# A change to a kernel

A Trainium2 kernel in raw Bass. Each change is traced through the code before it is run; then its result is given, and at the end why.

## The inputs

From the reference program:

~~~python
D_MODEL = 1024
BATCH = 1
SEQ = 128
DEPTH = 1
DEC_BATCH = 1
DEC_SEQ = 512
PAST_LEN = 256
GRID_W = 64
HG_WIDTH = D_MODEL // 2
HG_DK = 128
HG_HEADS = HG_WIDTH // HG_DK
HG_DV = HG_WIDTH // HG_HEADS
HY_WIDTH = D_MODEL - HG_WIDTH
N_IN = 5 * HG_WIDTH + 3 * HY_WIDTH
CHUNK = 64
CONV_W = 3
D_FF = 2816
HY_BANDS = 16
HY_EMB = 1 + 2 * HY_BANDS
HY_ORDER = 64
HY_TARGET = 1e-2
HY_FAST = 0.3
HY_SLOW = 1.5
EPS = 1e-6
kernel_name = "hybrid_hgrn2_hyena_diffusion_step"
F32 = jnp.float32
_drawn_inputs = setup_inputs
def setup_inputs(seed: int = 0) -> dict:
    key = jax.random.key(seed)
    ks = jax.random.split(key, 32)
    n = lambda k, s, sc: jax.random.normal(k, s, F32) * sc
    D = D_MODEL
    return {
        "x_prompt": n(ks[0], (BATCH, SEQ, D), 1.0),
        "x_sample": n(ks[1], (DEC_BATCH, DEC_SEQ, D), 1.0),
        "state_hgrn": n(ks[2], (DEC_BATCH, DEPTH, 2, HG_HEADS, HG_DK, HG_DV), 0.5),
        "c": n(ks[3], (DEC_BATCH, D), 1.0),
        "c_ctx": n(ks[4], (D,), 1.0),
        "w_in": n(ks[5], (DEPTH, D, N_IN), D ** -0.5),
        "w_out": n(ks[6], (DEPTH, D, D), D ** -0.5),
        "ada_w": n(ks[7], (DEPTH, D, 6 * D), 0.5 * D ** -0.5),
        "ada_b": n(ks[8], (DEPTH, 6 * D), 0.02),
        "norm1_w": 1.0 + n(ks[9], (DEPTH, D), 0.05),
        "norm2_w": 1.0 + n(ks[10], (DEPTH, D), 0.05),
        "hg_lb_fwd": n(ks[11], (DEPTH, HG_WIDTH), 1.0),
        "hg_lb_bwd": n(ks[12], (DEPTH, HG_WIDTH), 1.0),
        "hg_norm_w": 1.0 + n(ks[13], (DEPTH, HG_WIDTH), 0.05),
        "hy_conv_w": n(ks[14], (DEPTH, CONV_W, 3 * HY_WIDTH), 0.6),
        "hy_w1": n(ks[15], (DEPTH, HY_EMB, HY_ORDER), HY_EMB ** -0.5),
        "hy_b1": n(ks[16], (DEPTH, HY_ORDER), 0.1),
        "hy_freq1": 1.0 + n(ks[17], (DEPTH, HY_ORDER), 0.05),
        "hy_w2": n(ks[18], (DEPTH, HY_ORDER, HY_ORDER), HY_ORDER ** -0.5),
        "hy_b2": n(ks[19], (DEPTH, HY_ORDER), 0.1),
        "hy_freq2": 1.0 + n(ks[20], (DEPTH, HY_ORDER), 0.05),
        "hy_w3": n(ks[21], (DEPTH, HY_ORDER, 2 * HY_WIDTH), HY_ORDER ** -0.5),
        "hy_d": n(ks[22], (DEPTH, HY_WIDTH), 1.0),
        "hy_norm_w": 1.0 + n(ks[23], (DEPTH, HY_WIDTH), 0.05),
        "ffn_w_up": n(ks[24], (DEPTH, D, 2 * D_FF), D ** -0.5),
        "ffn_conv_w": n(ks[25], (DEPTH, CONV_W, 2 * D_FF), 0.6),
        "ffn_w_down": n(ks[26], (DEPTH, D_FF, D), D_FF ** -0.5),
        "final_norm_w": 1.0 + n(ks[27], (D,), 0.05),
    }
def setup_inputs(seed=0):
    import zlib
    import numpy as np
    out = dict(_drawn_inputs(seed))
    spreads = {}
    factors = {'state_hgrn': 8.0,
     'norm2_w': 4.025,
     'hg_norm_w': 8.0,
     'hy_b1': 8.0,
     'hy_freq1': 8.0,
     'hy_b2': 7.586,
     'hy_freq2': 8.0,
     'hy_norm_w': 5.827}
    for name, (base, spread) in spreads.items():
        noise = np.random.default_rng([zlib.crc32(name.encode()), seed]).standard_normal(out[name].shape)
        drawn = base * np.exp(spread * noise) if base else spread * noise
        out[name] = __import__('jax').numpy.asarray(drawn.astype(out[name].dtype))
    for name, factor in factors.items():
        out[name] = (out[name] * factor).astype(out[name].dtype)
    return out
~~~

## The kernel

This version passes the check below. Parts that the changes do not touch are left out, as marked.

~~~python
import math
from contextlib import ExitStack
import numpy as np
import concourse.bass as bass
from concourse import mybir
F32 = mybir.dt.float32
F32R = mybir.dt.float32r
U32 = mybir.dt.uint32
U8 = mybir.dt.uint8
ALU = mybir.AluOpType
ACT = mybir.ActivationFunctionType
AX = mybir.AxisListType
P = 128
D = 1024
KD = D // P
TS, TP = 512, 128
T = TS + TP
NT = T // P
# ... lines 19 to 25 left out
HEADS = 4
HW = 512
NC = HW // P
# ... lines 29 to 32 left out
LEVELS = 7
EPS = 1e-6
SCALE = P ** -0.5
# ... lines 36 to 40 left out
SPLITS = 4
# ... lines 42 to 44 left out
for _name, _n in (("c", KD), ("c_ctx", KD), ("norm1", KD), ("norm2", KD), ("ada_b", 6 * KD),
                  ("lb_f", NC), ("lb_b", NC), ("hg_norm", NC), ("hy_d", NC), ("hy_norm", NC),
                  ("hy_conv", 3 * 3 * NC), ("ffn_conv", 3 * 2 * NF),
                  ("b1", 1), ("fr1", 1), ("b2", 1), ("fr2", 1)):
    VEC[_name] = _at
# ... lines 50 to 61 stand in the diff
    if kind == "hy":
        return 5 * HW + (i % 3) * HW + (i // 3) * P
    return {"q": 0, "ff": 1, "fb": 2, "g": 4}[kind] * HW + i * P
FINE = (8, 9)
ADA_BLOCKS = (0, 1, 2, 3, 4, 5, 6, 7, 10, 11)
MIXED = 4 * len(FINE)
ADA1, IV, PROJ, ADA2, WOUT, ADA3 = 8, 4, MIXED - 4 + (len(TILES) - MIXED + 4) // 2, 8, 4, 4
SLOT_IV = ADA1
SLOT_PROJ = SLOT_IV + IV
# ... lines 71 to 77 left out
for _f0, _nf in ROUNDS:
    _counts = [RAW] * _nf + 2 * [min(4, _nf - f) // 2 for f in range(0, _nf, 4)]
    for _n in _counts:
# ... lines 81 to 87 stand in the diff
WOUT_UNITS = [(half, n, p) for half in range(2) for n in range(2) for p in range(2)]
def ffn_halves(r):
# ... lines 90 to 100 stand in the diff
        half, n2, p = WOUT_UNITS[n - UNIT_WOUT]
        return SLOT_WOUT + 2 * n2 + half, p
    return FFN_UNITS[n - UNIT_FFN]
ADA_ORDER = (0, 1, 2, 3, 4, 5, 8, 9, 6, 7, 10, 11)
ADA_EARLY = 4
PIECES = 4
def ada_source(e, q):
    b = ADA_ORDER[e]
    if b in FINE:
# ... lines 110 to 117 stand in the diff
LEAD = 3
# ... lines 119 to 127 stand in the diff
                out += [("ada", e, 2 * j), ("ada", e, 2 * j + 1)]
    return out + [("weight", n) for n in range(UNIT_WOUT + LEAD, NU)]
STREAM = stream()
PLACE = {item: r for r, item in enumerate(STREAM)}
assert len(PLACE) == len(STREAM) == NU + PIECES * len(ADA_ORDER)
def unit_last():
    out, plain, down = [], 0, 0
    def token_major(pairs, name, value):
        nonlocal plain
        for _ in range(pairs - 1):
# ... lines 138 to 145 stand in the diff
    for r, (_, nf) in enumerate(ROUNDS):
        order = ffn_halves(r)
        out.extend(("half_made", made + order.index((u, 1)) + 1) for u in range(2 * nf))
        made += len(order)
        for _ in range(2):
            down += NT
            token_major(nf // 2, "down_made", down)
# ... lines 153 to 155 left out
def constants():
# ... lines 157 to 159 left out
    c["masks"] = np.stack([((i >> (l + 1)) == (j >> (l + 1))) & ((i >> l) != (j >> l))
# ... lines 161 to 189 left out
def ap(t, offset, dims):
    base = t[:]
    return bass.AP(tensor=base.tensor, offset=offset, ap=[base.ap[0], *[list(d) for d in dims]])
def build(nc, io):
# ... lines 194 to 197 left out
    def sem(name):
        if name not in sems:
            sems[name] = ctx.enter_context(nc.semaphore(name))
        return sems[name]
    with ctx:
# ... lines 203 to 205 left out
        h_hi = sb(ctx, "h_hi", [KD, T], F32R)
        h_lo = sb(ctx, "h_lo", [KD, T], F32R)
# ... lines 208 to 247 left out
        vtok = sb(heads_v, "vtok", [NT, HW])
# ... lines 249 to 251 left out
        ut = sb(turned, "ut", [NT, HW])
# ... lines 253 to 258 left out
        masks = sb(hg, "masks", [LEVELS, P], U8)
        KK = sb(hg, "KK", [2, T])
        kc = sb(hg, "kc", [2, T])
        qs = sb(hg, "qs", [T])
# ... lines 263 to 265 left out
        kdiag = kc[:, 1, :]
        scores = sb(hg, "scores", [T])
# ... lines 268 to 274 left out
        hy = ExitStack()
        tab = sb(hy, "tab", [2 * 2 * 2 * 2 * P])
        ptab = sb(hy, "ptab", [2, 2, TP])
        U = sb(hy, "U", [2, 2, 2, HW])
        Up = sb(hy, "Up", [2, HW])
# ... lines 280 to 284 left out
        grow1 = sb(hy, "grow1", [2, D])
        hy.close()
# ... lines 287 to 301 left out
        ps = ctx.enter_context(nc.psum_tensor("ps", [P, 8, 512], F32))
# ... lines 303 to 305 left out
        def banks(b, n=T, off=0):
            return ap(ps, b * 512 + off, [(1, n)])
        def linker(eng, own):
            count = {}
            def link(ins, name=None):
                name = name or own
                count[name] = count.get(name, 0) + 1
                ins.then_inc(sem(name), 1)
                eng.wait_ge(sem(name), count[name])
# ... lines 315 to 319 left out
        def unit_free(eng, n):
            name, value = UNIT_LAST[n]
# ... lines 322 to 330 stand in the diff
        def ada_buffer(e):
            if e >= ADA_EARLY:
# ... lines 333 to 347 stand in the diff
        def y_parts(i):
            return (slice(0, 1), slice(1, 2)) if i == NT - 1 else (slice(0, 2),)
# ... lines 350 to 353 left out
        def _(eng):
# ... lines 355 to 382 left out
            load(ptab_k[:, :, :], io["ptab"][:, 0], "ld_ktab")
# ... lines 384 to 390 left out
            eng.wait_ge(sem("state_stored"), 16 * HEADS)
        @block.gpsimd
        def _(eng):
# ... lines 394 to 398 left out
            def gate_out(which):
                eng.wait_ge(sem("mod_ready"), ADA_ORDER.index(5 + 6 * which) + 1)
# ... lines 401 to 404 left out
            eng.wait_ge(sem("h_split"), KD)
# ... lines 406 to 412 left out
            eng.wait_ge(sem("head_steps"), (HEADS - 1) * STEPS + KTURN + 1)
            eng.wait_ge(sem("scores_taken"), HEADS * 8)
            load(tab[:, :].rearrange("p (a b c d) -> p a b c d", a=2, b=2, c=2), io["utab"], "ld_tab")
            store_state(HEADS - 1)
            eng.wait_ge(sem("head_steps"), HEADS * STEPS)
            load(ptab[:, :, :, :], io["ptab"][:, 1:3], "ld_ptab")
            eng.wait_ge(sem("udft"), 4)
# ... lines 420 to 429 left out
        def _(eng):
            link = linker(eng, "act_own")
            A = nc.scalar.activation
            def split_hi(n):
                if n >= NU:
                    return
                src = arrived(eng, ("weight", n))
                if n >= SPLITS:
                    unit_free(eng, n - SPLITS)
                A(w_hi[:, n % SPLITS, :], src, ACT.Copy).then_inc(sem("hi_ready"), 1)
            def spread(src, pad, half, name):
                if half == 0:
                    A(pad[:, 1:1 + 5 * PADROW].rearrange("p (r c) -> p r c", c=PADROW)[:, :, 0:GRID],
                      src.rearrange("p (r c) -> p r c", c=GRID), ACT.Copy).then_inc(sem(name), 1)
                else:
                    A(pad[:, 1 + 5 * PADROW:1 + PADS].rearrange("p (r c) -> p r c", c=PADROW)[:, :, 0:GRID],
                      src[:, 0:3 * GRID].rearrange("p (r c) -> p r c", c=GRID), ACT.Copy)
                    A(pad[:, 1 + PADS:1 + CONV], src[:, 3 * GRID:HT], ACT.Copy).then_inc(sem(name), 1)
            def ada_row(e):
                eng.wait_ge(sem("ada_used"), 2 * e + 2)
                behind = 1 if e >= ADA_EARLY else 2
                if e >= behind:
                    eng.wait_ge(sem("ada_cols"), e + 1 - behind)
                A(ada_buffer(e), ps[:, ADA_BANK[e], :], ACT.Copy).then_inc(sem("ada_row"), 1)
# ... lines 454 to 469 left out
            A(silu_c[:, :, 1], v("c_ctx", 0, KD), ACT.Silu).then_inc(sem("silu_c"), 1)
# ... lines 471 to 497 left out
            split_hi(0)
            split_hi(1)
            eng.wait_ge(sem("gain_ready"), 1)
            def take_odd(n):
                cs = n % 2
# ... lines 503 to 505 left out
                A(part[:, cs, :], ps[:, 4 + 2 * cs + 1, :], ACT.Copy).then_inc(sem("kodd"), 1)
            for k in range(KD):
                modulate(k)
                if k == 4:
# ... lines 510 to 521 stand in the diff
                    if j:
                        eng.wait_ge(sem("head_steps"), h * STEPS + j)
                    A(kc[:, j % 2, :], ap(KK, 0, [(2 << j, T >> (j + 1)), (T + (1 << j), 2), (1, 1 << j)]),
# ... lines 525 to 531 stand in the diff
                    A(o_hg[:, h, :], banks(6), ACT.Square).then_inc(sem("osq_ready"), 1)
                if j == NORM:
                    eng.wait_ge(sem("head_steps"), h * STEPS + NORM + 1)
                    A(o_hg[:, h, :], banks(4), ACT.Sqrt, scale=1.0 / P, bias=eps[:, :]).then_inc(sem("rms_ready"), 1)
# ... lines 536 to 542 stand in the diff
                src = ps[:, half_bank(n), 0:HT]
                for unit in ahead(n):
                    split_hi(unit)
                if n in ADA_TURN:
                    ada_row(ADA_TURN[n])
                eng.wait_ge(sem("half_made"), n + 1)
                if kind == "q":
                    if i:
                        eng.wait_ge(sem("head_steps"), (i - 1) * STEPS + DIAG + 1)
                    A(qs[:, c0:c0 + HT], src, ACT.Silu).then_inc(sem("half_free"), 1)
                elif kind == "g":
                    if i:
                        eng.wait_ge(sem("heads_done"), i)
                    A(gs[:, c0:c0 + HT], src, ACT.Silu).then_inc(sem("half_free"), 1)
                elif kind in ("ff", "fb"):
                    d = int(kind == "ff")
                    if i:
                        eng.wait_ge(sem("scores_taken"), (i - 1) * 8 + 8)
                        eng.wait_ge(sem("head_steps"), (i - 1) * STEPS + KTURN + 1)
                    A(TT[0][:, d * T + c0:d * T + c0 + HT], src, ACT.Sigmoid)
                    A(KK[:, 1 - d, c0:c0 + HT], src, ACT.Sigmoid, scale=-1.0).then_inc(sem("half_free"), 1)
                else:
                    at = HY_TILES.index(i)
                    if at < 2:
                        eng.wait_ge(sem("pad_zero"), 1)
                    else:
                        eng.wait_ge(sem("hy_conv"), at - 1)
# ... lines 570 to 578 stand in the diff
                for cs in range(2):
                    n = 2 * m + cs
                    eng.wait_ge(sem("udft"), n + 1)
                    if m:
                        eng.wait_ge(sem("uspec_ready"), n - 1)
                    A(prod[:, cs, 0, :], ps[:, UDFT_BANKS[m][2 * cs + 1], :], ACT.Copy).then_inc(sem("uodd"), 1)
# ... lines 585 to 591 stand in the diff
                    A(x1[:, n, i, :], ps[:, HG_BANKS[(n * NT + i) % 2], :], ACT.Copy).then_inc(sem("raw_taken"), 1)
                for k in range(2):
                    split_hi(UNIT_WOUT + 4 + 2 * n + k)
            for c in range(NC):
# ... lines 596 to 598 left out
                A(ap(zc, 0, [(1, 2), (GRID, ROWS), (2, GRID // 2)]),
                  ps[:, Z_BANKS[c % 2][0], :].rearrange("p (e r c) -> p e r c", e=2, r=ROWS), ACT.Copy,
                  scale=knorm[:, 1, c:c + 1]).then_inc(sem("z_taken"), 1)
                eng.wait_ge(sem("zp_made"), c + 1)
                A(zc[:, TS:T], ps[:, Z_BANKS[c % 2][1], 0:TP], ACT.Copy,
# ... lines 604 to 610 left out
            A(rhy[:, 1, :], rhy[:, 0, :], ACT.Sqrt, scale=1.0 / HW, bias=eps[:, :]).then_inc(sem("rms_ready"), 1)
# ... lines 612 to 614 left out
            def scale_tile(i):
# ... lines 616 to 618 left out
                A(xn[:, i % 2, :].rearrange("p (n c) -> p n c", c=HW), x1[:, :, i, :], ACT.Copy,
                  scale=stat[:, 1, 1, i:i + 1]).then_inc(sem("xn_ready"), 1)
            def modulate_tile(i):
                s = int(i == NT - 1)
                if i >= 2:
                    eng.wait_ge(sem("h_split"), KD + i - 1)
                for k in range(KD // 2 if i in SHARED else KD):
                    if k % 4 == 0:
                        eng.wait_ge(sem("x_turned"), 2 * i + k // 4 + 1)
                    last = A(hf2[:, i % 2, k * P:(k + 1) * P], ps[:, TURN_BANKS[i] + k // 4, k % 4 * P:(k % 4 + 1) * P],
                             ACT.Identity, scale=gain[:, 1, k, s:s + 1], bias=mod[:, 3 * KD + k, s:s + 1])
                last.then_inc(sem("h_full"), 1)
            def take_half(n, t, gv, half):
                eng.wait_ge(sem("half_made"), n + 1)
# ... lines 633 to 658 left out
            for r, (f0, nf) in enumerate(ROUNDS):
                for u, half in ffn_halves(r):
# ... lines 661 to 668 left out
                    elif half:
# ... lines 670 to 672 left out
                        A(a_hi[:, f, :], actf[:, :], ACT.Copy).then_inc(sem("ahi_ready"), 1)
# ... lines 674 to 690 left out
        def _(eng):
            link = linker(eng, "dve_own")
            V = nc.vector
            def split_lo(n):
                if n >= NU:
                    return
                r = PLACE["weight", n]
                eng.wait_ge(sem("hi_ready"), n + 1)
                if n >= SPLITS:
                    unit_free(eng, n - SPLITS)
                V.tensor_tensor(w_lo[:, n % SPLITS, :], raw[:, r % RING, :],
                                w_hi[:, n % SPLITS, :].bitcast(F32), ALU.subtract).then_inc(sem("lo_ready"), 1)
# ... lines 703 to 707 left out
            def split_tile(i):
                buf, cols = hf2[:, i % 2, :].rearrange("p (k t) -> p k t", t=P), slice(i * P, (i + 1) * P)
                eng.wait_ge(sem("h_full"), KD + i + 1)
# ... lines 711 to 745 left out
            def sum_groups(e):
                b = ADA_ORDER[e]
                cols = mod[:, 4 * b:4 * b + 4, :]
                eng.wait_ge(sem("ada_cols"), e + 1)
# ... lines 750 to 791 left out
            def join(n):
                m, cs = 1 - n // 2, n % 2
                eng.wait_ge(sem("kodd"), n + 1)
                even = ps[:, 4 + 2 * cs, :]
                link(V.tensor_tensor(kspec[:, m, 0, cs, :], even, part[:, cs, :], ALU.add))
                first, second = (even, part[:, 0, :]) if cs == 0 else (part[:, 1, :], even)
                link(V.tensor_tensor(kspec[:, m, 1, cs, :], first, second, ALU.subtract), "kspec_ready")
            for k in range(KD):
# ... lines 800 to 802 left out
            for n in range(1, 4):
                if n == 3:
                    eng.wait_ge(sem("kdft"), 4)
                    link(V.tensor_copy(kspec_p[:, :, :], ps[:, 0:2, :]), "kspec_ready")
# ... lines 807 to 813 stand in the diff
                fb = NC * d + h
                link(V.tensor_scalar(t0, t0, bound[:, 4, fb:fb + 1], bound[:, 3, fb:fb + 1], ALU.mult, ALU.add))
                link(V.tensor_scalar(KK[:, d, :], KK[:, d, :], bound[:, 4, fb:fb + 1], None, ALU.mult),
                     "k_next" if d else None)
            def start_head(h):
                link(V.tensor_tensor(kdiag, KK[:, 0, :], KK[:, 1, :], ALU.add))
                if h:
                    eng.wait_ge(sem("head_steps"), (h - 1) * STEPS + OUT + 1)
                link(V.scalar_tensor_tensor(out=QQ[:, :, :], in0=ap(qs, 0, [(0, 2), (1, T)]), scalar=SCALE,
                                            in1=ap(TT[0], 0, [(T, 2), (1, T)]), op0=ALU.mult, op1=ALU.mult), "qk_next")
            def pass_k(h, j):
                if not LEVEL0 <= j < KTURN:
                    return
                l = j - LEVEL0
                s, t = 1 << l, TT[l % 2]
                nb, n = T // (2 * s), T // s
                both = ap(KK, 0, [(2 * s, nb), (T + s, 2), (1, s)])
                eng.wait_ge(sem("kc_ready"), LEVELS * h + l + 1)
                link(V.tensor_tensor(both, both, ap(t, n + 1, [(2, nb), (-n - 1, 2), (0, s)]), ALU.mult), "k_next")
# ... lines 833 to 839 stand in the diff
                s = 1 << l
                nb, n = T // (2 * s), T // s
                t, t2 = TT[l % 2], TT[(l + 1) % 2]
                both = [(2 * s, nb), (T + s, 2), (1, s)]
                eng.wait_ge(sem("head_steps"), h * STEPS + j + 1)
# ... lines 845 to 851 stand in the diff
                for d in range(2):
                    for n in range(3):
                        c = n if d == 0 else 3 - n
                        at = (0, 1, 2)[n] if d == 0 else 2 - n
                        idx = c if d == 0 else c - 1
                        prev = state0[:, d, h, :] if n == 0 else states[:, d, at - 1 if d == 0 else at + 1, :]
                        col = (NT + c) if d == 0 else c
                        link(V.scalar_tensor_tensor(out=states[:, d, at, :], in0=prev, scalar=t7[:, col:col + 1],
# ... lines 860 to 863 left out
            def finish_head(h):
                eng.wait_ge(sem("rms_ready"), h + 1)
                link(V.reciprocal(o_hg[:, h, :], o_hg[:, h, :]))
                link(V.scalar_tensor_tensor(out=o_hg[:, h, :], in0=banks(6), scalar=v("hg_norm", h),
                                            in1=o_hg[:, h, :], op0=ALU.mult, op1=ALU.mult))
                link(V.tensor_tensor(o_hg[:, h, :], o_hg[:, h, :], gs[:, :], ALU.mult), "heads_done")
            def step(h, j):
                if j < KTURN:
                    take_level(h, j)
                elif j == KV:
# ... lines 874 to 880 stand in the diff
            link(V.memset(ap(padm, PAD - 1, [(PAD, 2), (1, 1)]), 0.0), "pad_zero")
            for n in range(NH):
                kind, i = TILES[n // 2]
                if step_at(n):
                    pass_k(*step_at(n))
                for unit in ahead(n):
                    split_lo(unit)
# ... lines 888 to 892 left out
                if n % 2 and kind in ("ff", "fb"):
                    eng.wait_ge(sem("half_free"), n + 1)
                    bound_gates(i, int(kind == "fb"))
                if step_at(n):
# ... lines 897 to 902 stand in the diff
                    taps = [v("hy_conv", (w * 3 + what) * NC + c) for w in range(3)]
                    out = cv[:, :] if what == 1 else x2[:, c, :]
                    conv(padm[:, HY_TILES.index(i) % 2, :], out, taps, "hy_conv")
# ... lines 906 to 908 left out
            eng.wait_ge(sem("state_stored"), 16 * HEADS)
            def join_u(m):
                for cs in range(2):
                    eng.wait_ge(sem("uodd"), 2 * m + cs + 1)
                    even, odd = ps[:, UDFT_BANKS[m][2 * cs], :], prod[:, cs, 0, :]
                    link(V.tensor_tensor(U[:, m, 0, cs, :], even, odd, ALU.add))
                    link(V.tensor_tensor(U[:, m, 1, 1 - cs, :], even, odd, ALU.subtract), "uspec_ready")
# ... lines 916 to 930 left out
            eng.wait_ge(sem("half_made"), NH)
            link(V.tensor_copy(h_hi[:, 0:NC, :], o_hg[:, :, :]))
            link(V.tensor_tensor(h_lo[:, 0:NC, :], o_hg[:, :, :], h_hi[:, 0:NC, :].bitcast(F32), ALU.subtract), "heads_split")
            join_u(1)
            split_lo(UNIT_WOUT + LEAD)
            multiply(0)
            multiply(1)
            eng.wait_ge(sem("up_ready"), 1)
# ... lines 939 to 948 left out
            def split_y(c):
                at = (NC + c) * T
# ... lines 951 to 971 left out
            eng.wait_ge(sem("rms_ready"), HEADS + 1)
# ... lines 973 to 989 left out
            eng.wait_ge(sem("raw_taken"), 2 * NT)
# ... lines 991 to 1035 left out
            for r, (f0, nf) in enumerate(ROUNDS):
                for u, half in ffn_halves(r):
# ... lines 1038 to 1042 left out
                    eng.wait_ge(sem("half_free"), n_half)
# ... lines 1044 to 1072 left out
        def _(eng):
            mm = nc.tensor.matmul
            def split_product(out, lhs, rhs, first, last):
                mm(out, lhs[0], rhs[0], start=first, stop=False)
                mm(out, lhs[0], rhs[1], start=False, stop=False)
                return mm(out, lhs[1], rhs[0], start=False, stop=last)
            def unit_ready(n):
                eng.wait_ge(sem("hi_ready"), n + 1)
                eng.wait_ge(sem("lo_ready"), n + 1)
                return w_hi[:, n % SPLITS, :], w_lo[:, n % SPLITS, :]
            def ada_quad(e, j):
# ... lines 1084 to 1086 left out
                elif j == 0 and bank in ADA_BANK[:e]:
                    eng.wait_ge(sem("ada_row"), e - ADA_BANK[:e][::-1].index(bank))
# ... lines 1089 to 1093 left out
            def ada_turn(e):
# ... lines 1095 to 1100 left out
                last.then_inc(sem("ada_cols"), 1)
# ... lines 1102 to 1110 left out
            mm(ps[0:NHID, 1, 0:TP], w1[0:NEMB, :], feats[0:NEMB, TS:T], start=True, stop=True).then_inc(sem("hid_made"), 1)
# ... lines 1112 to 1116 left out
            mm(ps[0:NHID, 1, 0:TP], w2[0:NHID, :], hid[0:NHID, 0, TS:T], start=True, stop=True).then_inc(sem("hid_made"), 1)
# ... lines 1118 to 1169 left out
            for n in range(2, 4):
# ... lines 1171 to 1174 left out
                if n == 2:
                    eng.wait_ge(sem("h_full"), KD)
                    mm(ps[:, 0, :], ptab_k[:, 0, :], filt[:, 0, NT - 1, :], start=True, stop=True)
                    mm(ps[:, 1, :], ptab_k[:, 1, :], decay[:, NT - 1, :], start=True, stop=True).then_inc(sem("kdft"), 1)
            def token_major(unit0, pairs, lhs, name, before, bank=range(NT), part=None, tiles_first=False):
                steps = [(p, i) for p in part or range(pairs) for i in range(NT)]
                if tiles_first:
                    steps.sort(key=lambda step: (step[1] // 2, step[1] < 2 and step[0] == pairs - 1, step[1]))
                for p, i in steps:
                    unit = unit0 + p
                    if i == 0:
                        unit_ready(unit)
                    hi, lo = (w[:, unit % SPLITS, :] for w in (w_hi, w_lo))
                    for kk in range(2):
                        k = 2 * p + kk
                        before(p, i, k)
                        last = split_product(ps[:, bank[i], :], [x[:, k, i * P:(i + 1) * P] for x in lhs],
                                             [x[:, kk * HW:(kk + 1) * HW] for x in (hi, lo)],
                                             k == 0, k == 2 * pairs - 1)
                    if p == pairs - 1:
                        last.then_inc(sem(name), 1)
                    elif i == NT - 1:
                        last.then_inc(sem("unit_done"), 1)
            def before_v(p, i, k):
                if i == 0:
# ... lines 1200 to 1208 stand in the diff
                    eng.wait_ge(sem("qk_next"), 8 * h + 1)
# ... lines 1210 to 1216 stand in the diff
                    eng.wait_ge(sem("kc_ready"), LEVELS * h + l + 1)
# ... lines 1218 to 1227 stand in the diff
                    eng.wait_ge(sem("scores_taken"), 8 * h + 7)
                    for d in range(2):
                        for n, c in enumerate((0, 1, 2, 4) if d == 0 else (1, 2, 3, 4)):
                            last = nc.tensor.transpose(ps[:, 4 + d, n * P:(n + 1) * P], KK[:, d, c * P:(c + 1) * P], ident[:, :])
                elif j == KV:
                    eng.wait_ge(sem("ktok_ready"), h + 1)
                    for d in range(2):
                        for n, c in enumerate((0, 1, 2, 4) if d == 0 else (1, 2, 3, 4)):
                            last = mm(ps[:, 4 + d, n * P:(n + 1) * P], ktok[:, d, n, :], vtok[:, c, h * P:(h + 1) * P],
                                      start=True, stop=True)
                elif j == OUT:
                    eng.wait_ge(sem("new_states"), h + 1)
                    eng.wait_ge(sem("scores_taken"), 8 * h + 8)
                    for c in range(NT):
                        out = ps[:, 6, c * P:(c + 1) * P] if c < 4 else ps[:, 7, 0:P]
                        cols = slice(c * P, (c + 1) * P)
                        last = mm(out, vtok[:, c, h * P:(h + 1) * P], scores[:, cols], start=True, stop=(c == 4))
                        if c < 4:
                            sf = state0[:, 0, h, :] if c == 0 else states[:, 0, c - 1, :]
                            sbk = state0[:, 1, h, :] if c == 3 else states[:, 1, c, :]
                            mm(out, sf, QQ[:, 1, cols], start=False, stop=False)
                            last = mm(out, sbk, QQ[:, 0, cols], start=False, stop=True)
                elif j == NORM:
                    eng.wait_ge(sem("osq_ready"), h + 1)
                    mm(ps[:, 4, :], ones[:, :], o_hg[:, h, 0:TS], start=True, stop=True)
                    last = mm(ps[:, 5, 0:TP], ones[:, :], o_hg[:, h, TS:T], start=True, stop=True)
                last.then_inc(sem("head_steps"), 1)
            def half_product(n, unit, half):
                bank = half_bank(n)
                hi, lo = unit_ready(unit)
                for k in range(KD):
                    cols = slice(half * HT, (half + 1) * HT)
                    last = split_product(ps[:, bank, 0:HT], [x[:, k * P:(k + 1) * P] for x in (hi, lo)],
                                         (h_hi[:, k, cols], h_lo[:, k, cols]), k == 0, k == KD - 1)
                last.then_inc(sem("half_made"), 1)
            def turn_u(i):
                for c in range(NC):
                    if i < 4:
                        e, k = divmod(i, 2)
                        src = ap(u_hy, c * T + 2 * P * k + e, [(2, P)])
                    else:
# ... lines 1269 to 1328 stand in the diff
                        last = split_product(ps[:, HG_BANKS[at % 2], :], [x[:, k, i * P:(i + 1) * P] for x in (h_hi, h_lo)],
                                             [w[:, k % 2 * HW:(k % 2 + 1) * HW] for w in units[k // 2]], k == 0, k == NC - 1)
                    last.then_inc(sem("hg_mixed"), 1)
            def sum_channels(c):
                eng.wait_ge(sem("ysq_ready"), c + 1)
                for i in range(NT):
                    last = mm(ps[:, SUMS, c * NT + i:c * NT + i + 1], sq[:, i * P:(i + 1) * P], ones[:, 0:1],
# ... lines 1336 to 1339 left out
            def z_sample(c):
# ... lines 1341 to 1343 left out
                for e in range(2):
                    for n, (m, cs) in enumerate(((0, 0), (0, 1), (1, 0), (1, 1))):
                        lhs = U[:, m, cs, 0, cols] if e == 0 else U[:, m, 1 - cs, 1, cols]
                        last = mm(ps[:, Z_BANKS[c % 2][0], e * 256:(e + 1) * 256], lhs,
                                  ap(tab, ((m * 2 + cs) * 2 + e) * 2 * P, [(1, 2 * P)]), start=(n == 0), stop=(n == 3))
                last.then_inc(sem("z_made"), 1)
# ... lines 1350 to 1369 stand in the diff
            z_prompt(3)
            units = [unit_ready(UNIT_WOUT + 4 + p) for p in range(4)]
            def mix(i, ns=(0, 1)):
                order = [(n, k) for n in ns for k in range(NC, KD)]
                if i == 0:
                    order.sort(key=lambda step: step[1])
                for n, k in order:
                    if i == 0 and n == 0:
                        if k == KD - 1:
                            sum_channels(2)
                        eng.wait_ge(sem("y_split"), k - NC + 1)
                    last = split_product(ps[:, MIX_BANKS[i] + n, :], [x[:, k, i * P:(i + 1) * P] for x in (h_hi, h_lo)],
                                         [w[:, k % 2 * HW:(k % 2 + 1) * HW] for w in units[2 * n + (k - NC) // 2]],
                                         k == NC, k == KD - 1)
                    if i == NT - 1 and k == KD - 1:
                        last.then_inc(sem("wout_used"), 1)
                    elif k == KD - 1 and n == 1:
# ... lines 1387 to 1389 left out
            def turn_tile(i):
                eng.wait_ge(sem("xn_ready"), i + 1)
                for k in range(KD):
# ... lines 1393 to 1401 left out
            eng.wait_ge(sem("h_full"), KD + 1)
# ... lines 1403 to 1407 left out
            def before_half(n):
                at = n - NH
                if at >= 3:
                    eng.wait_ge(sem("half_free"), n - 2)
                if at == 0:
                    eng.wait_ge(sem("h_split"), KD + 3)
# ... lines 1414 to 1419 left out
                if at == 4:
                    eng.wait_ge(sem("h_split"), KD + NT)
# ... lines 1422 to 1442 left out
def lay_out(x):
# ... lines 1444 to 1461 left out
    def slot(*parts):
        nonlocal s
        at = 0
# ... lines 1465 to 1510 left out
~~~

## The check

Each version is built for the chip and then run in the instruction-level simulator with its race detector on. The run must end, and the outputs must be finite and agree with the reference within bounds. A version can fail by a data race, a semaphore race, a deadlock, NaN or inf, wrong values, a read of memory that it has not written, or a refusal by the build. The simulator fills memory that was never written with NaN and refuses most reads of bytes that still belong to an earlier tile.

## Change 1, to the kernel above

~~~diff
--- before.py
+++ after.py
@@ -50,12 +50,15 @@
     _at += _n
 NVEC = _at
 HY_TILES = [3 * _c + _what for _c in range(NC) for _what in (0, 1)] + [3 * _c + 2 for _c in range(NC)]
+_at_hy = iter(HY_TILES)
 TILES = []
 for _g in range(HEADS):
-    TILES += [("q", _g), ("ff", _g), ("fb", _g), ("hy", HY_TILES[2 * _g]), ("hy", HY_TILES[2 * _g + 1]), ("g", _g)]
-TILES += [("hy", _i) for _i in HY_TILES[2 * HEADS:]]
+    TILES += [("q", _g), ("ff", _g), ("fb", _g)] + [("hy", next(_at_hy)) for _ in range(2 if _g else 0)] + [("g", _g)]
+TILES += [("hy", _i) for _i in _at_hy]
 STEPS = 12
-FIRST_STEP = 7
+FIRST_STEP = 3
+HEAD_TILES = 3
+HEAD_STEPS = 2 * HEAD_TILES - FIRST_STEP
 DIAG, LEVEL0, KTURN, KV, OUT, NORM = 0, 1, 8, 9, 10, 11
 def tile_column(tile):
     kind, i = tile
@@ -81,7 +84,6 @@
         FFN_UNITS += [(_s, _u) for _u in range(_n)]
         _s += 1
 NSLOT = _s
-UNIT_TILE = IV
 UNIT_WOUT = IV + len(TILES)
 UNIT_FFN = UNIT_WOUT + 2 * WOUT
 NU = UNIT_FFN + len(FFN_UNITS)
@@ -90,11 +92,14 @@
     units = range(2 * ROUNDS[r][1])
     first = 4 if r == 0 else 0
     return [(u, half) for half in range(2) for u in units[:first]] + [(u, half) for u in units[first:] for half in range(2)]
+def tile_unit(t):
+    return IV // 2 + t if t < HEAD_TILES else IV + t
+IV_UNITS = (0, 1, HEAD_TILES + 2, HEAD_TILES + 3)
 def weight_source(n):
-    if n < IV:
-        return SLOT_IV + n, 0
+    if n in IV_UNITS:
+        return SLOT_IV + IV_UNITS.index(n), 0
     if n < UNIT_WOUT:
-        t = n - UNIT_TILE
+        t = n - (IV // 2 if n < HEAD_TILES + 2 else IV)
         at = t - (MIXED - IV)
         return (SLOT_IV + IV + t, 0) if at < 0 else (SLOT_IV + MIXED + at // 2, at % 2)
     if n < UNIT_FFN:
@@ -110,8 +115,8 @@
         return SLOT_IV + PIECES * FINE.index(b) + q, 1
     return ADA_SLOTS[2 * ADA_BLOCKS.index(b) + q // 2], q % 2
 def ada_half(e):
-    i = e - ADA_EARLY
-    return 5 + 12 * (i // 2) + 5 * (i % 2)
+    i = e - ADA_EARLY + 1
+    return 1 + 12 * (i // 2) + 5 * (i % 2)
 ADA_QUAD = {ada_half(e) + j: (e, j) for e in range(ADA_EARLY, len(ADA_ORDER)) for j in range(2)}
 ADA_TURN = {ada_half(e) + 2: e for e in range(ADA_EARLY, len(ADA_ORDER))}
 ADA_SUM = {ada_half(e) + 3: e for e in range(ADA_EARLY, len(ADA_ORDER))}
@@ -119,9 +124,9 @@
 LEAD_FFN = 4
 def stream():
     out = [("ada", e, q) for e in range(ADA_EARLY) for q in range(PIECES)]
-    out += [("weight", n) for n in range(UNIT_TILE + LEAD)]
-    for t in range(len(TILES)):
-        out.append(("weight", UNIT_TILE + t + LEAD))
+    out += [("weight", n) for n in range(IV + HEAD_TILES + LEAD)]
+    for t in range(HEAD_TILES, len(TILES)):
+        out.append(("weight", IV + t + LEAD))
         for n in (2 * t, 2 * t + 1):
             if n in ADA_QUAD:
                 e, j = ADA_QUAD[n]
@@ -138,8 +143,9 @@
             plain += 1
             out.append(("unit_done", plain))
         out.append((name, value))
-    token_major(IV, "v_bank", NT)
-    out.extend(("half_made", 2 * t + 2) for t in range(len(TILES)))
+    halves = [("half_made", 2 * t + 2) for t in range(len(TILES))]
+    out += [("unit_done", 1), ("unit_done", 2), *halves[:HEAD_TILES], ("unit_done", 3), ("v_bank", NT), *halves[HEAD_TILES:]]
+    plain = IV - 1
     out.extend(("hg_mixed", NT * (n + 1)) for _, n, _ in WOUT_UNITS[:4])
     out.extend(("wout_used", n + 1) for _, n, _ in WOUT_UNITS[4:])
     made = 2 * len(TILES)
@@ -322,9 +328,12 @@
             eng.wait_ge(sem(name), value)
         NH = 2 * len(TILES)
         def half_bank(n):
-            return n % 3 if n < NH else 5 + (n - NH) % 3
+            if n < 2 * HEAD_TILES:
+                return 5 + n % 3
+            return (2, 0, 1)[n % 3] if n < NH else 5 + (n - NH) % 3
         def step_at(n):
-            return divmod(n - FIRST_STEP, STEPS) if FIRST_STEP <= n < FIRST_STEP + HEADS * STEPS else None
+            return divmod(n - FIRST_STEP, STEPS) if 2 * HEAD_TILES <= n < FIRST_STEP + HEADS * STEPS else None
+        FIRST_AT = ((2, 3), (3, 1), (3, 4))
         ADA_BANK = (2, 2, 0, 1) + (3,) * (len(ADA_ORDER) - ADA_EARLY)
         TURN_BANK = 3
         V_BANKS = (2, 3, 0, 1, 4)
@@ -333,15 +342,19 @@
                 return ap(ktok, 0, [(1, HW)])
             return row_e[:, :] if e % 2 == 0 else feats[:, 0:HW]
         def ahead(n):
-            return (UNIT_TILE + n // 2 + LEAD,) if n % 2 == 0 else ()
+            if n < 2 * HEAD_TILES:
+                return {0: (4, 5), 2: (6,), 4: (7,)}.get(n, ())
+            return (IV + n // 2 + LEAD,) if n % 2 == 0 else ()
         def sizes(i):
             return ap((part, arg)[i % 2], 0, [(HW, 2), (1, HW)])
-        def score_bank(j):
-            return 6 if j and j % 2 else 4
-        U_BANKS = (3, 2, 0, 1, 4)
-        UDFT_BANKS = ((3, 2, 0, 1), (4, 5, 6, 7))
-        HG_BANKS = (2, 3)
-        Z_BANKS, SUMS = ((4, 5), (6, 3)), 7
+        def score_bank(h, j):
+            return 6 if j and j % 2 or h == 0 and j < HEAD_STEPS else 4
+        U_BANKS = (4, 5, 6, 7, 3)
+        FIRST_TURN = FIRST_STEP + HEADS * STEPS
+        UDFT_BANKS = ((4, 5, 6, 7), (1, 2, 3, 0))
+        UDFT_PROMPT = 4
+        HG_BANKS = (6, 7)
+        Z_BANKS, SUMS = ((4, 5), (2, 3)), 7
         MIX_BANKS = (0, 2, 4, 6, 0)
         TURN_BANKS = (0, 2, 4, 2, 0)
         SHARED = (1, 2, 4)
@@ -510,12 +523,9 @@
                     take_odd(0)
             for n in range(1, 4):
                 take_odd(n)
-            for n in range(2, UNIT_TILE + LEAD):
+            for n in range(2, SPLITS):
                 split_hi(n)
             eng.wait_ge(sem("kspec_ready"), 5)
-            for i in range(NT):
-                eng.wait_ge(sem("v_bank"), i + 1)
-                A(vtok[:, i, :], ps[:, V_BANKS[i], :], ACT.Copy).then_inc(sem("v_ready"), 1)
             def step(h, j):
                 if j < KTURN - 1:
                     eng.wait_ge(sem("k_next"), 8 * h + j + 1)
@@ -525,7 +535,7 @@
                       ACT.Copy).then_inc(sem("kc_ready"), 1)
                 if j == KTURN:
                     eng.wait_ge(sem("head_steps"), h * STEPS + KTURN + 1)
-                    eng.wait_ge(sem("ada_cols"), ADA_EARLY + 2 * h + 2)
+                    eng.wait_ge(sem("ada_cols"), ADA_EARLY + 2 * h + 1)
                     A(ktok[:, :, :, :], banks(4, 2 * 512), ACT.Copy).then_inc(sem("ktok_ready"), 1)
                 if j == OUT:
                     eng.wait_ge(sem("head_steps"), h * STEPS + OUT + 1)
@@ -536,7 +546,20 @@
             def take_u(i):
                 eng.wait_ge(sem("u_turned"), i + 1)
                 A(ut[:, i, :], ps[:, U_BANKS[i], :], ACT.Copy).then_inc(sem("ut_ready"), 1)
+            def first_steps():
+                split_hi(8)
+                for j in range(HEAD_STEPS):
+                    step(0, j)
+                    if j == 1:
+                        split_hi(9)
+                for i in range(NT):
+                    eng.wait_ge(sem("v_bank"), i + 1)
+                    A(vtok[:, i, :], ps[:, V_BANKS[i], :], ACT.Copy).then_inc(sem("v_ready"), 1)
             for n in range(NH):
+                if n == 2 * HEAD_TILES:
+                    first_steps()
+                if n > FIRST_TURN:
+                    take_u(n - FIRST_TURN - 1)
                 kind, i = TILES[n // 2]
                 half = n % 2
                 c0 = half * HT
@@ -570,9 +593,6 @@
                     spread(src, padm[:, at % 2, :], half, "half_free")
                 if step_at(n):
                     step(*step_at(n))
-                if n >= NH - 2:
-                    for i in (0, 1) if n == NH - 2 else (2, 3):
-                        take_u(i)
             take_u(4)
             eng.wait_ge(sem("state_stored"), 16 * HEADS)
             for m in range(2):
@@ -585,7 +605,7 @@
                 if m == 0:
                     split_hi(UNIT_WOUT + LEAD)
             eng.wait_ge(sem("udft"), 5)
-            A(Up[:, :, :], banks(0, 2 * 512), ACT.Copy).then_inc(sem("up_ready"), 1)
+            A(Up[:, :, :], banks(UDFT_PROMPT, 2 * 512), ACT.Copy).then_inc(sem("up_ready"), 1)
             for n in range(2):
                 for i in range(NT):
                     eng.wait_ge(sem("hg_mixed"), n * NT + i + 1)
@@ -807,7 +827,7 @@
                 join(n)
                 if n < 3:
                     split_lo(n - 1)
-            for n in range(2, UNIT_TILE + LEAD):
+            for n in range(2, SPLITS):
                 split_lo(n)
             def bound_gates(h, d):
                 t0 = TT[0][:, (1 - d) * T:(2 - d) * T]
@@ -833,7 +853,7 @@
             def take_level(h, j):
                 if j == DIAG:
                     eng.wait_ge(sem("head_steps"), h * STEPS + j + 1)
-                    link(V.scalar_tensor_tensor(out=scores[:, :], in0=banks(score_bank(j)), scalar=SCALE,
+                    link(V.scalar_tensor_tensor(out=scores[:, :], in0=banks(score_bank(h, j)), scalar=SCALE,
                                                 in1=ap(ident, 0, [(0, NT), (1, P)]), op0=ALU.mult, op1=ALU.mult), "scores_taken")
                     return
                 l = j - LEVEL0
@@ -845,7 +865,7 @@
                 link(V.tensor_tensor(ap(QQ, 0, both), ap(QQ, 0, both), ap(t, 1, [(2, nb), (n - 1, 2), (0, s)]), ALU.mult), "qk_next")
                 link(V.tensor_tensor(ap(t2, 0, [(nb, 2), (1, nb)]), ap(t, 0, [(n, 2), (2, nb)]),
                                      ap(t, 1, [(n, 2), (2, nb)]), ALU.mult))
-                link(V.copy_predicated(scores[:, :], ap(masks, l * P, [(0, NT), (1, P)]), banks(score_bank(j))), "scores_taken")
+                link(V.copy_predicated(scores[:, :], ap(masks, l * P, [(0, NT), (1, P)]), banks(score_bank(h, j))), "scores_taken")
             def make_states(h):
                 eng.wait_ge(sem("head_steps"), h * STEPS + KV + 1)
                 t7 = TT[LEVELS % 2]
@@ -874,7 +894,6 @@
                     make_states(h)
                 elif j == NORM:
                     finish_head(h)
-            eng.wait_ge(sem("v_bank"), NT)
             eng.wait_ge(sem("ld_hg"), 32)
             link(V.tensor_copy(masks[:, :, :], ap(QQ, 0, [(P, LEVELS), (1, P)]).bitcast(U32)))
             link(V.memset(ap(padm, 0, [(PAD, 2), (PADROW, ROWS + 1)]), 0.0))
@@ -897,6 +916,13 @@
                     step(*step_at(n))
                 if n % 2 and kind == "fb":
                     start_head(i)
+                if n == 2 * HEAD_TILES - 1:
+                    split_lo(8)
+                    for j in range(HEAD_STEPS):
+                        pass_k(0, j)
+                        step(0, j)
+                        if j == 1:
+                            split_lo(9)
                 if n % 2 and kind == "hy":
                     eng.wait_ge(sem("half_free"), n + 1)
                     c, what = divmod(i, 3)
@@ -1200,9 +1226,22 @@
                     eng.wait_ge(sem("h_split"), k + 1)
                 if p == 0 and i == 2 and k == 0:
                     eng.wait_ge(sem("kspec_ready"), 5)
-            token_major(0, IV, (h_hi, h_lo), "v_bank", before_v, V_BANKS)
-            def chunk(j, c):
-                b = score_bank(j)
+            def value_units(ps0, after):
+                for p in ps0:
+                    hi, lo = unit_ready(IV_UNITS[p])
+                    for i in range(NT):
+                        for kk in range(2):
+                            k = 2 * p + kk
+                            before_v(p, i, k)
+                            last = split_product(ps[:, V_BANKS[i], :], [x[:, k, i * P:(i + 1) * P] for x in (h_hi, h_lo)],
+                                                 [x[:, kk * HW:(kk + 1) * HW] for x in (hi, lo)], k == 0, k == KD - 1)
+                        if p == IV - 1:
+                            last.then_inc(sem("v_bank"), 1)
+                        elif i == NT - 1:
+                            last.then_inc(sem("unit_done"), 1)
+                        after(p, i)
+            def chunk(h, j, c):
+                b = score_bank(h, j)
                 return ps[:, b, c * P:(c + 1) * P] if c < 4 else ps[:, b + 1, 0:P]
             def step(h, j):
                 if j == DIAG:
@@ -1210,7 +1249,7 @@
                     if h:
                         eng.wait_ge(sem("rms_ready"), h)
                     for c in range(NT):
-                        last = mm(chunk(j, c), kdiag[:, c * P:(c + 1) * P], qs[:, c * P:(c + 1) * P], start=True, stop=True)
+                        last = mm(chunk(h, j, c), kdiag[:, c * P:(c + 1) * P], qs[:, c * P:(c + 1) * P], start=True, stop=True)
                 elif j < KTURN:
                     l = j - LEVEL0
                     s = 1 << l
@@ -1218,10 +1257,12 @@
                     eng.wait_ge(sem("qk_next"), 8 * h + 1 + l)
                     if j == 1 and h:
                         eng.wait_ge(sem("heads_done"), h)
-                    if j >= 2:
+                    if h == 0 and j <= HEAD_STEPS:
+                        eng.wait_ge(sem("scores_taken"), j)
+                    elif j >= 2:
                         eng.wait_ge(sem("scores_taken"), 8 * h + j - 1)
                     for c in range(NT):
-                        last = mm(chunk(j, c), kc[:, l % 2, c * P:(c + 1) * P],
+                        last = mm(chunk(h, j, c), kc[:, l % 2, c * P:(c + 1) * P],
                                   ap(QQ, c * P, [(2 * s, P // (2 * s)), (T + s, 2), (1, s)]), start=True, stop=True)
                 elif j == KTURN:
                     eng.wait_ge(sem("k_next"), 8 * h + 8)
@@ -1269,60 +1310,62 @@
                         src = u_hy[:, c, TS:T]
                     last = nc.tensor.transpose(ps[:, U_BANKS[i], c * P:(c + 1) * P], src, ident[:, :])
                 last.then_inc(sem("u_turned"), 1)
+            def first_steps(p, i):
+                if (p, i) in FIRST_AT:
+                    step(0, FIRST_AT.index((p, i)))
+            value_units((0, 1), lambda p, i: None)
             for n in range(NH):
-                if n < 3:
-                    eng.wait_ge(sem("v_ready"), V_BANKS.index(n) + 1)
-                else:
+                if n == 2 * HEAD_TILES:
+                    value_units((2, 3), first_steps)
+                if 2 * HEAD_TILES <= n < 2 * HEAD_TILES + 3:
+                    eng.wait_ge(sem("v_ready"), V_BANKS.index(half_bank(n)) + 1)
+                elif n >= 3:
                     eng.wait_ge(sem("half_free"), n - 2)
-                if n == 3:
+                half_product(n, tile_unit(n // 2), n % 2)
+                if n == 2 * HEAD_TILES:
+                    eng.wait_ge(sem("v_ready"), V_BANKS.index(3) + 1)
+                if n == 2 * HEAD_TILES + 1:
                     eng.wait_ge(sem("v_ready"), NT)
-                half_product(n, UNIT_TILE + n // 2, n % 2)
                 if n in ADA_QUAD:
                     ada_quad(*ADA_QUAD[n])
                 if n in ADA_TURN:
                     ada_turn(ADA_TURN[n])
                 if step_at(n):
                     step(*step_at(n))
-                if n == NH - 2:
+                if n == FIRST_TURN:
                     eng.wait_ge(sem("u_ready"), NC)
+                    eng.wait_ge(sem("rms_ready"), HEADS)
+                if n == FIRST_TURN + 2:
+                    eng.wait_ge(sem("heads_done"), HEADS)
+                if n == FIRST_TURN + 4:
                     eng.wait_ge(sem("ada_taken"), len(ADA_ORDER))
-                    turn_u(0)
-                    eng.wait_ge(sem("half_free"), NH - 2)
-                    turn_u(1)
-            eng.wait_ge(sem("half_free"), NH - 1)
-            turn_u(2)
-            eng.wait_ge(sem("half_free"), NH)
-            turn_u(3)
+                if n >= FIRST_TURN:
+                    turn_u(n - FIRST_TURN)
             eng.wait_ge(sem("ld_tab"), 16)
+            eng.wait_ge(sem("ut_ready"), 4)
             for m in range(2):
                 if m:
-                    eng.wait_ge(sem("heads_done"), HEADS)
+                    eng.wait_ge(sem("half_free"), NH)
                     eng.wait_ge(sem("ut_ready"), NT)
                 for cs in range(2):
-                    if (m, cs) == (0, 1):
-                        eng.wait_ge(sem("rms_ready"), HEADS)
-                        turn_u(4)
                     for e in range(2):
-                        if (m, cs) == (0, 0):
-                            eng.wait_ge(sem("ut_ready"), 2 * e + 2)
-                        elif m == 0:
-                            eng.wait_ge(sem("ut_ready"), 4)
                         for k in range(2):
                             table = ap(tab, ((cs * 2 + e) * 2 + k) * 2 * P + m * P, [(1, P)])
                             last = mm(ps[:, UDFT_BANKS[m][2 * cs + e], :], table, ut[:, 2 * e + k, :],
                                       start=(k == 0), stop=(k == 1))
                     last.then_inc(sem("udft"), 1)
-            eng.wait_ge(sem("uspec_ready"), 2)
+            eng.wait_ge(sem("uspec_ready"), 1)
             eng.wait_ge(sem("ld_ptab"), 16)
-            mm(ps[:, 0, :], ptab[:, 0, 0, :], ut[:, NT - 1, :], start=True, stop=True)
-            mm(ps[:, 1, :], ptab[:, 0, 1, :], ut[:, NT - 1, :], start=True, stop=True).then_inc(sem("udft"), 1)
+            for cs in range(2):
+                last = mm(ps[:, UDFT_PROMPT + cs, :], ptab[:, 0, cs, :], ut[:, NT - 1, :], start=True, stop=True)
+            last.then_inc(sem("udft"), 1)
             eng.wait_ge(sem("heads_split"), 1)
             for n in range(2):
                 units = [unit_ready(UNIT_WOUT + 2 * n + p) for p in range(2)]
                 for i in range(NT):
                     at = n * NT + i
-                    if at == 1:
-                        eng.wait_ge(sem("uspec_ready"), 1)
+                    if at == 0:
+                        eng.wait_ge(sem("uspec_ready"), 2)
                     if at >= 2:
                         eng.wait_ge(sem("raw_taken"), at - 1)
                     for k in range(NC):
@@ -1350,20 +1393,20 @@
             def z_prompt(c):
                 if c == 0:
                     eng.wait_ge(sem("zspec_ready"), 3)
-                if c == 1:
-                    eng.wait_ge(sem("raw_taken"), 2 * NT)
                 if c >= 2:
                     eng.wait_ge(sem("z_ready"), c - 1)
                 for cs in range(2):
                     last = mm(ps[:, Z_BANKS[c % 2][1], 0:TP], Up[:, cs, c * P:(c + 1) * P], ptab[:, 1, cs, :],
                               start=(cs == 0), stop=(cs == 1))
                 last.then_inc(sem("zp_made"), 1)
+            eng.wait_ge(sem("up_ready"), 1)
             z_sample(0)
             z_sample(1)
             z_prompt(0)
             z_sample(2)
             z_prompt(1)
             z_sample(3)
+            eng.wait_ge(sem("raw_taken"), 2 * NT)
             sum_channels(0)
             z_prompt(2)
             sum_channels(1)
~~~

### Trace

1. Inventory.
- Tiles: `TILES` puts no hy tiles in group 0. `FIRST_STEP` is 3, with new `HEAD_TILES` 3 and `HEAD_STEPS` 3.
- Units: `tile_unit`, `IV_UNITS`, `weight_source`, `ada_half`, `stream` and `unit_last` are reordered.
- Banks: `half_bank`, `score_bank`, `U_BANKS`, `UDFT_BANKS`, `UDFT_PROMPT`, `HG_BANKS` and `Z_BANKS` change.
- Scalar: v copies move into `first_steps`, `take_u` moves to n>51, the `ada_cols` wait drops by one, and Up is read from bank 4.
- Vector: only units up to 3 are split early, the `v_bank` wait is removed, and three steps run at n=5.
- Tensor: value units 0,1 come first, then halves 0..5, then value units 2,3 with steps inside. turn_u runs at n=51..55. The waits around udft, hg, z and sums change.

2. Counts. `HY_TILES` is 0,1,3,4,6,7,9,10,2,5,8,11. Group 0 has 4 tiles, groups 1 to 3 have 6 each, and 6 remain: 28 tiles, NH=56, UNIT_WOUT=32. Units 0,1 are values, 2,3,4 are tiles 0..2, 5,6 are values, and 7 is tile 3. `weight_source` uses t=n-2 below 5 and t=n-4 from 7, which agrees with `tile_unit`. The stream holds weights 0..9, then 10..34, then 35 on. `ada_half` gives 6,13,18,25,30,37,42,49, all at least 6, so the loop from t=3 emits every piece and the length assert holds.

3. `unit_last` against Tensor. Units 0,1 give unit_done 1,2; units 2,3,4 give half_made 2,4,6; unit 5 gives unit_done 3; unit 6 gives v_bank 5; unit 7 gives half_made 8. `value_units` increments unit_done at i=4 for p=0,1,2 and v_bank for p=3. `plain = IV - 1` lets later units count from 4. They match.

4. Does the first half product read h before it is split? `before_v` for p=0,1 waits only up to h_split 4, while `half_product(0)` reads k=0..7. Tensor has, however, passed `kspec_ready` 5 at (p=0,i=2), and unit 2 needs lo_ready 3. Vector issues both after its `for k in range(KD)` loop, and the Trainium skill (TensorE page) calls that queue strict FIFO. The loop body is left out, but its place precedes both. The joins wait on their own semaphores, so the splits are behind them.

5. Early split waits. Scalar at n=0 splits 4 and 5, needing unit_done 1,2, which Tensor reaches with units 0,1 alone. At n=2 unit 6 needs half_made 2, and at n=4 unit 7 needs half_made 4; Tensor n=3 wants only half_free 1. Unit 8 needs half_made 6, and n=5 wants half_free 3. Vector follows the same order. No cycle.

6. The three early steps.
- Tensor at (2,3): DIAG wants qk_next 1, from `start_head(0)` after half_free 6. Banks 6,7 held halves 4,5, freed by then.
- Vector takes scores_taken 1. Scalar has given kc_ready 1 on k_next 1; Vector pass_k(0,1) gives k_next 2.
- Scalar step 1 wants k_next 2 and head_steps 1, then split 9 wants unit_done 3, given at (2,4), before Tensor's next step.
- Tensor at (3,1): kc_ready 1, qk_next 1, scores_taken 1. Vector takes 2, splits 9, and runs pass_k(0,2) on kc_ready 2.
- Tensor at (3,4): kc_ready 2, qk_next 2, scores_taken 2. Vector takes 3. Scalar step 2 wants k_next 3 and head_steps 2.

All progress. Is bank 6 reused too soon? `j <= HEAD_STEPS` waits scores_taken j for j=1,2,3, exactly the preceding reader. At j=4 the bank is 4, and at j=5 scores_taken 4 covers bank 6 from j=3.

7. Value banks 2,3,0,1,4 stay open across halves in 5,6,7 and scores in 6,7. No other start flag lands in them, so the written-bits survive. Afterwards n=6 takes bank 2 (v_ready 1), n=7 bank 0 (3), n=8 bank 1 (4). Ada bank 3 is used at n=6 after v_ready 2. Bank 4 scores begin at n=7 after v_ready 5. n=9 reuses bank 2 on half_free 7.

8. Middle trip, head 1. ff is at n=10, where Scalar waits scores_taken 8 and head_steps 9. Step 7 is on Tensor at n=10; KTURN is at n=11, which needs half_free 9, already given, and k_next 8 from Vector's pass at n=10. No cycle. start_head(1) at n=13 wants head_steps 11, and OUT is on Tensor at n=13 after new_states from n=12. g(1) at n=18 wants heads_done 1, made at n=14.

9. ktok shared with ada rows. KTURN falls at n=11,23,35,47; ada turns fall at 8,15,20,27,32,39,44,51. ada_cols is then 5,7,9,11, equal to the new `ADA_EARLY + 2 * h + 1`. Rows written at 15,27,39,51 wait for quads at 14,26,38,50, which Tensor runs after KV at 12,24,36,48. The reads are finished.

10. The removed Vector `v_bank` wait preceded the masks and padm writes. Could these overlay something still read? Before that point Vector has passed kodd 4, so the filter products are complete; what was between was the value products, reading w and h, which remain live. The allocations and the issue conditions of ld_hg are left out. If that load waited for v_bank, Vector could not reach split_lo(4) and a stall would follow; no printed line shows this.

11. turn_u. n=51: bank 4 after rms_ready 4, from NORM at n=50; the last ada_turn precedes it on Tensor. n=52: bank 5, the same Sqrt read. n=53: heads_done 4 frees 6,7. n=55: ada_taken 12 frees bank 3, with Vector's sum at n=52. u_ready 4 can only follow hy tiles; tile 10 is at n=46,47, and the last four hy tiles keep places 24..27. Scalar takes 0..3 at n=52..55, each turned one trip before. ut is written only after Tensor's OUT reads, as u_turned proves.

12. udft. m=0 writes 4..7 after ut_ready 4. m=1 writes 1,2,3,0 after half_free 56 and ut_ready 5. The prompt writes 4,5 after uspec_ready 1, which follows Scalar's uodd 1 and Vector's own reads. hg banks 6,7 wait uspec_ready 2. Scalar's m=1 reads need uspec 1,2, already available.

13. z. Bank 4 and 5 reuse waits up_ready 1. Bank 3 was read by join_u(1), and bank 2 by Scalar's copy that gives uodd 3, for which join_u(1) waits, all ahead of the `multiply` calls; z_sample's own wait is left out, but for bank 3 z_prompt(0) waits zspec_ready 3 ahead of z_prompt(1), and for bank 2 the up_ready 1 wait covers Scalar's uodd 3 copy, which precedes the Up copy on Scalar. SUMS bank 7 waits raw_taken 10, before `sum_channels(0)`; Scalar reaches that count before any z copy, so no loop. mix(0) uses 0,1; mix(1) uses 2,3 only after mix(0) passed y_split 4, behind all z reads.

14. Weighing. No fault is found in printed lines. The riskiest access is the first half product's read of h at k=4..7, closed by `eng.wait_ge(sem("kspec_ready"), 5)` together with the lo_ready wait. The remaining doubt is the removed v_bank wait with its unseen overlays. The forecast is that the version passes.

Verdict before the run: it passes the check (chance of passing: 82 in 100).

### Result

The version passed the check. It also gave the right result on a Trainium2 chip.

## Why change 1 passed

A near version deadlocked:

~~~text
DeadlockException: Deadlock detected!
simulate(): machine quiescent with 39 timeline(s) still parked — deadlock:
  core 0 I-125: parked on SemWait { wait: SyncWait { sync_type: semaphore, id: 117, ant_name: Some("hi_ready"), wait_mode: sem_ge_imm, wait_value: Some(8), wait_reg: None }, receive_overhead_ns: 0 }
  core 0 I-2083: parked on SemWait { wait: SyncWait { sync_type: semaphore, id: 128, ant_name: Some("head_steps"), wait_mode: sem_ge_imm, wait_value: Some(1), wait_reg: None }, receive_overhead_ns: 7 }
[cut]
~~~

From that version to this one:

~~~diff
--- before.py
+++ after.py
@@ -333,5 +333,5 @@
             return (2, 0, 1)[n % 3] if n < NH else 5 + (n - NH) % 3
         def step_at(n):
-            return divmod(n - FIRST_STEP, STEPS) if FIRST_STEP <= n < FIRST_STEP + HEADS * STEPS else None
+            return divmod(n - FIRST_STEP, STEPS) if 2 * HEAD_TILES <= n < FIRST_STEP + HEADS * STEPS else None
         FIRST_AT = ((2, 3), (3, 1), (3, 4))
         ADA_BANK = (2, 2, 0, 1) + (3,) * (len(ADA_ORDER) - ADA_EARLY)
@@ -536,5 +536,5 @@
                 if j == KTURN:
                     eng.wait_ge(sem("head_steps"), h * STEPS + KTURN + 1)
-                    eng.wait_ge(sem("ada_cols"), ADA_EARLY + 2 * h + 2)
+                    eng.wait_ge(sem("ada_cols"), ADA_EARLY + 2 * h + 1)
                     A(ktok[:, :, :, :], banks(4, 2 * 512), ACT.Copy).then_inc(sem("ktok_ready"), 1)
                 if j == OUT:
@@ -1331,5 +1331,5 @@
                 if n in ADA_TURN:
                     ada_turn(ADA_TURN[n])
-                if n >= 2 * HEAD_TILES and step_at(n):
+                if step_at(n):
                     step(*step_at(n))
                 if n == FIRST_TURN:
~~~

The easiest place to break was the early part of head 0. Its first `HEAD_STEPS` = 6 - 3 = 3 steps are issued by separate code (`first_steps` on Scalar and Tensor, the block at `n == 2 * HEAD_TILES - 1` on Vector), so `step_at` must give nothing at n = 3, 4, 5 on every engine. `2 * HEAD_TILES <= n` in `step_at` does that.

In the near version the bound was `FIRST_STEP <= n`. Only Tensor carried `n >= 2 * HEAD_TILES and step_at(n)`. At n=3 Vector ran `step(0, 0)` and waited for `head_steps` 1, which matches I-2083. Tensor issues that step only inside `value_units((2, 3), first_steps)`, after half 5, and there it first waits for `qk_next` 1, which Vector's `start_head(0)` gives only at n=5; that closes the cycle. Scalar at n=3 waited for `k_next` 1, which Vector's `bound_gates` gives at n=5. Scalar therefore stopped before `ahead(4)`, so only units 0 to 6 were split and `hi_ready` stayed at 7. The parked wait for 8 fits this; which engine I-125 belongs to is only likely, a load queue.

The second changed wait would also have stopped the run. At n=11 `ADA_EARLY + 2 * h + 2` is 6, while turns at n=8 and n=15 make `ada_cols` 5 and 6. Tensor's KV at n=12 needs `ktok_ready`, so n=15 is never reached (not run alone). `+ 1` asks for 5.

The rule comes from the code: a wait must not precede, on its own queue, work that its increment depends on.

The trace in hindsight. The forecast was right. Step 6 decided most of it: it walked the three early steps through `head_steps`, `k_next`, `kc_ready` and `scores_taken`, and the counts hold. It took for granted that the half loops skip n = 3 to 5; neither it nor the inventory names the new bound in `step_at`, where the near version broke. Step 9 closed the other differing wait with 5, 7, 9, 11, which recount correctly. Step 10 rested on left-out lines for `ld_hg` and the overlays; the pass settles that doubt for the checker, and the chip gave the right result too. Step 13 leaned on `zspec_ready` where z_sample's own wait is left out.

To carry over. When the first steps of a pipelined loop are hoisted out of it, check that every engine's loop skips exactly those trips, and recount each wait that names a turn made in a later trip of the producing engine.
